# A change to a kernel

A Trainium2 kernel in Tile. Each change is traced through the code before it is run; then its result is given, and at the end why.

## The inputs

From the reference program:

~~~python
D_MODEL = 2048
BATCH = 1
SEQ = 256
DEPTH = 1
HEAD_DIM = 128
N_ATTN_HEADS = 8
ATTN_WIDTH = N_ATTN_HEADS * HEAD_DIM
N_CONV_GROUPS = 8
CONV_CH = N_CONV_GROUPS * HEAD_DIM
MIX_WIDTH = ATTN_WIDTH + CONV_CH
IN_COLS = 3 * ATTN_WIDTH + 2 * CONV_CH
CONV_K = 31
MOBA_BLOCK = 256
MOBA_TOPK = 3
Q_CHUNK = 128
D_FF = -(-8 * D_MODEL // (3 * 256)) * 256
N_MOD = 6
RMS_EPS = 1e-6
LN_EPS = 1e-5
NEG_INF = -1e30
CHUNK = 64
N_META = 16
D_ATTN = D_MODEL // 2
ATTN_HEADS = D_ATTN // HEAD_DIM
POOL_WINDOWS = (2, 4, 8, 16)
N_POOL_GROUPS = len(POOL_WINDOWS)
D_POOL = D_MODEL // 2
POOL_GROUP_DIM = D_POOL // N_POOL_GROUPS
D_FF_2 = 11 * D_MODEL // 4
CONV_WIDTH = 3
Q_BLOCK = 128
EPS = 1e-6
SPLIT_SIZES = (D_ATTN, D_ATTN, D_ATTN, ATTN_HEADS, D_POOL, D_MODEL, D_MODEL)
SPLIT_IDX = tuple(int(i) for i in np.cumsum(SPLIT_SIZES)[:-1])
D_IN = sum(SPLIT_SIZES)
F_OFF = 3 * D_ATTN
_drawn_inputs = setup_inputs
def setup_inputs(seed=0):
    out = dict(first_inputs(seed))
    for name, value in second_inputs(seed + 1).items():
        if name != "x":
            out[name + "_2"] = value
    return out
def setup_inputs(seed=0):
    import zlib
    import numpy as np
    out = dict(_drawn_inputs(seed))
    spreads = {}
    factors = {'mix_pre_g': 7.378,
     'mix_post_g': 7.185,
     'conv_b': 4.908,
     'conv_ln_g': 7.377,
     'conv_ln_b': 8.0,
     'ffn_pre_g': 5.957,
     'ffn_post_g': 7.903,
     'mix_pre_g_2': 3.217,
     'mix_post_g_2': 11.642,
     'ffn_pre_g_2': 9.057,
     'ffn_conv_b_2': 21.383,
     'ffn_post_g_2': 65.15}
    for name, (base, spread) in spreads.items():
        noise = np.random.default_rng([zlib.crc32(name.encode()), seed]).standard_normal(out[name].shape)
        drawn = base * np.exp(spread * noise) if base else spread * noise
        out[name] = __import__('jax').numpy.asarray(drawn.astype(out[name].dtype))
    for name, factor in factors.items():
        out[name] = (out[name] * factor).astype(out[name].dtype)
    return out
~~~

## The kernel

This version passes the check below.

~~~python
from contextlib import ExitStack
import concourse.bass as bass
import concourse.tile as tile
from concourse import mybir
from concourse._compat import with_exitstack
F32 = mybir.dt.float32
FR = mybir.dt.float32r
BF = mybir.dt.bfloat16
AF = mybir.ActivationFunctionType
ALU = mybir.AluOpType
AX = mybir.AxisListType
D = 2048
KT = D // 128
S = 256
H = 8
HD = 128
CK = 31
DFF = 5632
FT = DFF // 128
NM = 16
L2 = NM + S
SCALE = HD ** -0.5
RMS_EPS = 1e-6
LN_EPS = 1e-5
NEG = -1e30
KO1 = 6
KO2 = 6
THIRDS = ((0, 4), (4, 8), (8, 11))
def _columns(spec):
    off, at = 0, {}
    for name, n in spec:
        at[name] = slice(off, off + n)
        off += n
    return at, off
C1, NC1 = _columns((
    ("ident", 128), ("ada_b", 96), ("mix_pre", 16), ("mix_post", 16),
))
C2, NC2 = _columns((
    ("mask", L2), ("conv_w", 8 * CK), ("conv_b", 8), ("ln_g", 8), ("ln_b", 8),
    ("ffn_pre", 16), ("ffn_post", 16),
    ("mix_pre_2", 16), ("mix_post_2", 16), ("ffn_pre_2", 16),
    ("bq", 8), ("bk", 8), ("bv", 8), ("bu", 8), ("bga", 16), ("bgp", 16), ("bf", 1),
    ("pool_scale", 8), ("conv_w_2", 3 * 88), ("conv_b_2", 88), ("meta_last", 32), ("meta_mask", NM),
))
@with_exitstack
def tile_two_blocks(ctx: ExitStack, tc: tile.TileContext, x, c, col1, col2, meta_t, ada, w_in_ko, w_in_t,
                    w_v, w_out_1, ffn_ko_1, ffn_half_1, ffn_up_1, ffn_dn_1, w_in_ko_2, w_f_2, w_in_t_2, pool_w_2,
                    w_gates_2, w_po_2, w_out_2, post_rows_2, ffn_ko_2, ffn_up_2, ffn_dn_2, out):
    nc = tc.nc
    cst = ctx.enter_context(tc.tile_pool(name="cst", bufs=1))
    slab = ctx.enter_context(tc.tile_pool(name="slab", bufs=1))
    wp = ctx.enter_context(tc.tile_pool(name="wp", bufs=4))
    tp = ctx.enter_context(tc.tile_pool(name="tp", bufs=4))
    sp = ctx.enter_context(tc.tile_pool(name="sp", bufs=4))
    ps = ctx.enter_context(tc.tile_pool(name="ps", bufs=1, space=bass.MemoryType.PSUM))
    V, A, PE = nc.vector, nc.scalar, nc.tensor
    def acc():
        return ps.tile([128, 512], F32, name="acc", tag="acc", bufs=6)
    def small_ps():
        return ps.tile([128, 512], F32, name="sps", tag="sps", bufs=2)
    def tmp():
        return tp.tile([128, 512], F32, name="tmp", tag="tmp")
    def col(n=2):
        return sp.tile([128, n], F32, name=f"col{n}", tag=f"col{n}")
    def take(tag):
        return slab.tile([128, 4352], F32, name=tag, tag=tag)
    def view(t, k, n, off=0):
        return t[:, off:off + k * n].rearrange("p (k n) -> p k n", n=n)
    def raw(src, n):
        t = wp.tile([128, 2048], F32, name="raw", tag="raw")
        nc.sync.dma_start(t[:, :n], src)
        return t
    def split(src, n):
        hi = wp.tile([128, 1024], FR, name="whi", tag="whi", bufs=3)
        lo = wp.tile([128, 1024], FR, name="wlo", tag="wlo", bufs=3)
        A.copy(hi[:, :n], src)
        V.tensor_sub(lo[:, :n], src, hi[:, :n].bitcast(F32))
        return hi, lo
    def split_act(hi, lo, src):
        A.copy(hi.bitcast(FR), src)
        V.tensor_sub(lo.bitcast(FR), src, hi)
    def mm3(o, wh, wl, xh, xl, start, stop):
        PE.matmul(o, lhsT=wh, rhs=xh, start=start, stop=False)
        PE.matmul(o, lhsT=wh, rhs=xl, start=False, stop=False)
        PE.matmul(o, lhsT=wl, rhs=xh, start=False, stop=stop)
    bgq, debt = [], [0.0]
    def later(cost, f):
        bgq.append((cost, f))
    def bg(us):
        debt[0] = min(debt[0] + us, us) if not bgq else debt[0] + us
        while bgq and debt[0] > 0:
            cost, f = bgq.pop(0)
            debt[0] -= cost
            f()
    def bg_all():
        while bgq:
            bgq.pop(0)[1]()
        debt[0] = 0.0
    def gemm_t(o, src, xh, xl, k0=0, nk=16):
        r = raw(src, nk * 128)
        for h in range(0, nk, 8):
            hi, lo = split(r[:, h * 128:(h + 8) * 128], 1024)
            for i in range(8):
                k = k0 + h + i
                s = slice(i * 128, i * 128 + 128)
                mm3(o, hi[:, s], lo[:, s], xh(k), xl(k), h + i == 0, h + i == nk - 1)
    def gemm_t32(o, src, x):
        r = raw(src, 2048)
        for k in range(KT):
            PE.matmul(o, lhsT=r[:, k * 128:k * 128 + 128], rhs=x[:, k], start=k == 0, stop=k == KT - 1)
    def gemm_n(o0, o1, src, xh, xl, ks, start, stop):
        r = raw(src, 2048)
        for h in range(2):
            hi, lo = split(r[:, h * 1024:(h + 1) * 1024], 1024)
            for i in range(2):
                k = ks[2 * h + i]
                s = slice(i * 512, i * 512 + 512)
                st = start and h + i == 0
                sp_ = stop and h == 1 and i == 1
                for t, o in ((0, o0), (1, o1)):
                    q = slice(t * 128, t * 128 + 128)
                    PE.matmul(o, lhsT=xh(k)[:, q], rhs=hi[:, s], start=st, stop=False)
                    PE.matmul(o, lhsT=xh(k)[:, q], rhs=lo[:, s], start=False, stop=False)
                    PE.matmul(o, lhsT=xl(k)[:, q], rhs=hi[:, s], start=False, stop=sp_)
    k1 = cst.tile([128, NC1], F32, name="k1")
    k2 = cst.tile([128, NC2], F32, name="k2")
    X = cst.tile([128, 2, D], F32, name="X")
    cb = cst.tile([128, D], F32, name="cb")
    ones = cst.tile([128, 128], F32, name="ones")
    mean_c = cst.tile([128, 128], F32, name="mean_c")
    mhalf = cst.tile([128, 16], F32, name="mhalf")
    junk_v = cst.tile([128, 512], BF, name="junk_v")
    junk_a = cst.tile([128, 512], BF, name="junk_a")
    hm = cst.tile([128, KT, NM], F32, name="hm")
    crow = wp.tile([128, 2048], F32, name="raw", tag="raw")
    nc.sync.dma_start(crow[0:1], c)
    nc.sync.dma_start(k1, col1)
    for t in range(2):
        for h in range(2):
            nc.sync.dma_start(X[:, t, h * 1024:(h + 1) * 1024], x[t, :, h * 1024:(h + 1) * 1024])
    V.memset(ones, 1.0)
    V.memset(mean_c, 1.0 / 1024)
    nc.gpsimd.memset(mhalf, -0.5)
    ident = k1[:, C1["ident"]]
    def kc(name):
        return k1[:, C1[name]] if name in C1 else k2[:, C2[name]]
    ada_b = kc("ada_b").rearrange("p (m k) -> p m k", k=16)
    def rsqrt(o, ss, n, eps):
        m = col(16)
        w = ss.shape[1]
        V.tensor_scalar(m[:, :w], ss, 1.0 / n, eps, op0=ALU.mult, op1=ALU.add)
        nc.gpsimd.tensor_tensor(o, m[:, :w], mhalf[:, :w], op=ALU.pow)
    def diag(rs):
        d = tp.tile([128, 2, 128], F32, name="diag", tag="diag", bufs=2)
        for t in range(2):
            V.tensor_scalar(d[:, t], ident, rs[:, t:t + 1], None, op0=ALU.mult)
        return d
    def sumsq_x(ss):
        for t in range(2):
            for q in range(4):
                A.activation(junk_a, X[:, t, q * 512:(q + 1) * 512], AF.Square, accum_out=ss[:, t, q:q + 1])
    def rstd_of(ss, n=D):
        s2, rs = col(2), col(2)
        V.tensor_reduce(s2, ss, axis=AX.X, op=ALU.add)
        rsqrt(rs, s2, n, RMS_EPS)
        return rs
    def ss_tile():
        return sp.tile([128, 2, 4], F32, name="ss4", tag="ss4")
    def norm_t(d, k):
        p = small_ps()
        for t in range(2):
            PE.matmul(p[:, t * 128:t * 128 + 128], lhsT=X[:, t, k * 128:k * 128 + 128], rhs=d[:, t],
                      start=True, stop=True)
        return p[:, :256]
    def ada_acc(m, k, o):
        r = raw(ada[m, k], 2048)
        for q in range(4):
            s = slice(q * 512, q * 512 + 512)
            V.scalar_tensor_tensor(junk_v, r[:, s], 1.0, cb[:, s], op0=ALU.mult, op1=ALU.mult,
                                   accum_out=o[:, q:q + 1])
    def scale_shift(msc, msh, gname, k, s):
        a = sp.tile([128, 2, 4], F32, name="ada4", tag="ada4")
        def end():
            ada_acc(msh, k, a[:, 1])
            r = col(2)
            V.tensor_reduce(r, a, axis=AX.X, op=ALU.add)
            V.tensor_add(s[:, 1:2], r[:, 1:2], ada_b[:, msh, k:k + 1])
            V.tensor_add(r[:, 0:1], r[:, 0:1], ada_b[:, msc, k:k + 1])
            V.scalar_tensor_tensor(s[:, 0:1], r[:, 0:1], 1.0, kc(gname)[:, k:k + 1], op0=ALU.add, op1=ALU.mult)
        return (lambda: ada_acc(msc, k, a[:, 0])), end
    def scsh():
        return sp.tile([128, 2], F32, name="scsh", tag="scsh", bufs=18)
    def gain_rows(G, m, post):
        ga = sp.tile([128, KT, 4], F32, name="gacc", tag="gacc", bufs=1)
        gc = sp.tile([128, KT], F32, name="gcol", tag="gcol", bufs=1)
        def one(k):
            ada_acc(m, k, ga[:, k])
        def chunk(q):
            s = slice(4 * q, 4 * q + 4)
            V.tensor_reduce(gc[:, s], ga[:, s], axis=AX.X, op=ALU.add)
            V.tensor_add(gc[:, s], gc[:, s], ada_b[:, m, s])
            V.tensor_mul(gc[:, s], gc[:, s], kc(post)[:, s])
            rows_from(G, gc, q)
        for q in range(4):
            for k in range(4 * q, 4 * q + 4):
                later(2.5, lambda k=k: one(k))
            later(1.2, lambda q=q: chunk(q))
    def rows_from(G, gc, q):
        d4 = tmp()
        for i in range(4):
            V.tensor_scalar(d4[:, i * 128:i * 128 + 128], ident, gc[:, 4 * q + i:4 * q + i + 1], None, op0=ALU.mult)
        p = small_ps()
        PE.matmul(p, lhsT=ones, rhs=d4, start=True, stop=True)
        A.copy(G[:, q * 512:(q + 1) * 512], p)
    def residual(yg, ssy):
        rs = rstd_of(ssy)
        ssx = ss_tile()
        for t in range(2):
            for q in range(4):
                s = slice(q * 512, q * 512 + 512)
                V.scalar_tensor_tensor(X[:, t, s], yg[:, t, s], rs[:, t:t + 1], X[:, t, s],
                                       op0=ALU.mult, op1=ALU.add)
                A.activation(junk_a, X[:, t, s], AF.Square, accum_out=ssx[:, t, q:q + 1])
        return ssx
    ssx = ss_tile()
    sumsq_x(ssx)
    for q in range(4):
        p = small_ps()
        PE.matmul(p, lhsT=ones[0:1, :], rhs=crow[0:1, q * 512:(q + 1) * 512], start=True, stop=True)
        A.activation(cb[:, q * 512:(q + 1) * 512], p, AF.Silu)
    dg = diag(rstd_of(ssx))
    HA, HB = take("HA"), take("HB")
    hh, hl = view(HA, KT, 256), view(HB, KT, 256)
    Cb = take("C")
    h32 = view(Cb, KT, 256)
    Bb = take("B")
    upad = view(Bb, 8, 286)
    V.memset(upad[:, :, 0:30], 0.0)
    Ab = take("A")
    cy = view(Ab, 8, 256)
    vt = view(Ab, 2, 1024, 2048)
    def hhf(k):
        return hh[:, k].bitcast(FR)
    def hlf(k):
        return hl[:, k].bitcast(FR)
    def h_tile(k, s, dgt):
        p = norm_t(dgt, k)
        V.tensor_scalar(h32[:, k], p, s[:, 0:1], s[:, 1:2], op0=ALU.mult, op1=ALU.add)
        split_act(hh[:, k], hl[:, k], h32[:, k])
    def glu(i, p):
        sg = tmp()
        A.activation(sg[:, :256], p[:, 256:], AF.Sigmoid)
        V.tensor_mul(upad[:, i, 30:], sg[:, :256], p[:, :256])
    cw = kc("conv_w").rearrange("p (i k) -> p i k", k=CK)
    def conv_taps(i, t0, t1):
        for t in range(t0, t1):
            u = upad[:, i, t:t + 256]
            if t == 0:
                V.tensor_scalar(cy[:, i], u, cw[:, i, 0:1], kc("conv_b")[:, i:i + 1], op0=ALU.mult, op1=ALU.add)
            else:
                V.scalar_tensor_tensor(cy[:, i], u, cw[:, i, t:t + 1], cy[:, i], op0=ALU.mult, op1=ALU.add)
    def conv_queue(i):
        for t0 in range(0, CK, 8):
            later(3.1, lambda t0=t0: conv_taps(i, t0, min(CK, t0 + 8)))
    accs = [acc() for _ in range(KO1)]
    for k in range(KT):
        s = scsh()
        for f in scale_shift(1, 0, "mix_pre", k, s):
            f()
        if k == 0:
            nc.sync.dma_start(k2, col2)
        h_tile(k, s, dg)
        w = raw(w_in_ko[k], 12 * 128)
        for i in range(KO1):
            for g in range(2):
                o = (2 * i + g) * 128
                PE.matmul(accs[i][:, g * 256:g * 256 + 256], lhsT=w[:, o:o + 128], rhs=h32[:, k],
                          start=k == 0 and g == 0, stop=k == KT - 1 and g == 1)
    for i in range(KO1):
        glu(i, accs[i])
        conv_queue(i)
    for i in range(KO1, 8):
        p = acc()
        for g in range(2):
            gemm_t32(p[:, g * 256:g * 256 + 256], w_in_t[2 * (i - KO1) + g], h32)
            bg(6.0)
        glu(i, p)
        conv_queue(i)
    for n in range(2):
        o = [acc(), acc()]
        for kq in range(4):
            w = raw(w_v[n, kq], 2048)
            for i in range(4):
                k = 4 * kq + i
                for t in range(2):
                    PE.matmul(o[t], lhsT=h32[:, k, t * 128:t * 128 + 128], rhs=w[:, i * 512:i * 512 + 512],
                              start=k == 0, stop=k == KT - 1)
            bg(6.5)
        for t in range(2):
            A.copy(vt[:, t, n * 512:n * 512 + 512], o[t])
    mh, ml = {}, {}
    def mix_slabs():
        mh[0], ml[0] = view(take("C"), KT, 256), view(take("D"), KT, 256)
    def ln_mean():
        p = small_ps()
        for i in range(8):
            PE.matmul(p[:, :256], lhsT=mean_c, rhs=cy[:, i], start=i == 0, stop=i == 7)
        for i in range(8):
            V.tensor_sub(cy[:, i], cy[:, i], p[:, :256])
    def ln_rest():
        p = small_ps()
        for i in range(8):
            sq = tmp()
            A.activation(sq[:, :256], cy[:, i], AF.Square)
            for t in range(2):
                PE.matmul(p[:, t:t + 1], lhsT=sq[:, t * 128:t * 128 + 128], rhs=ones[:, 0:1],
                          start=i == 0 and t == 0, stop=i == 7 and t == 1)
        rs = col(2)
        rsqrt(rs, p[:, 0:2], 1024, LN_EPS)
        d = diag(rs)
        pb = small_ps()
        PE.matmul(pb[:, :256], lhsT=ones, rhs=d, start=True, stop=True)
        rb = tmp()
        A.copy(rb[:, :256], pb[:, :256])
        for i in range(8):
            t = tmp()
            V.tensor_mul(t[:, :256], cy[:, i], rb[:, :256])
            A.activation(t[:, 256:], t[:, :256], AF.Silu, scale=kc("ln_g")[:, i:i + 1], bias=kc("ln_b")[:, i:i + 1])
            split_act(mh[0][:, 8 + i], ml[0][:, 8 + i], t[:, 256:])
    mix_slabs()
    later(3.0, ln_mean)
    later(6.0, ln_rest)
    sc2 = [scsh() for _ in range(KT)]
    def sc2_queue(k):
        for f in scale_shift(4, 3, "ffn_pre", k, sc2[k]):
            later(2.6, f)
    for k in range(8):
        sc2_queue(k)
    mask = kc("mask")
    m1 = mask[:, 16:272]
    def softmax(s_ap, o_ap, msk, cq=None):
        n = s_ap.shape[0]
        if cq is None:
            V.scalar_tensor_tensor(o_ap, s_ap, SCALE, msk, op0=ALU.mult, op1=ALU.add)
        else:
            V.scalar_tensor_tensor(o_ap, s_ap, cq, msk, op0=ALU.add, op1=ALU.add)
        prob(o_ap, n)
    def prob(o_ap, n):
        mx, sm = col(1), col(1)
        mx, sm = mx[:n], sm[:n]
        V.tensor_reduce(mx, o_ap, axis=AX.X, op=ALU.max, negate=True)
        A.activation(o_ap, o_ap, AF.Exp, bias=mx, accum_out=sm)
        V.reciprocal(sm, sm)
        A.activation(o_ap, o_ap, AF.Copy, scale=sm)
    def attn_head(h, qt, kt):
        p = small_ps()
        PE.matmul(p[:, 0:128], lhsT=qt[:, 0:128], rhs=kt[:, 0:128], start=True, stop=True)
        PE.matmul(p[:, 128:384], lhsT=qt[:, 128:256], rhs=kt, start=True, stop=True)
        s = tmp()
        softmax(p[:, 0:128], s[:, 0:128], m1[:, 128:256])
        softmax(p[:, 128:384], s[:, 128:384], m1)
        pt = small_ps()
        for i in range(3):
            PE.transpose(pt[:, i * 128:i * 128 + 128], s[:, i * 128:i * 128 + 128], ident)
        pts = tmp()
        A.copy(pts[:, :384], pt[:, :384])
        po = small_ps()
        hs = slice(h * 128, h * 128 + 128)
        PE.matmul(po[:, 0:256], lhsT=vt[:, 0, hs], rhs=pts[:, 0:256], start=True, stop=False)
        PE.matmul(po[:, 128:256], lhsT=vt[:, 1, hs], rhs=pts[:, 256:384], start=False, stop=True)
        split_act(mh[0][:, h], ml[0][:, h], po[:, :256])
    qk = view(Bb, 8, 256, 8 * 286)
    for h in range(H):
        p = acc()
        j = 2 * (8 - KO1) + 2 * h
        for g in range(2):
            gemm_t(p[:, g * 256:g * 256 + 256], w_in_t[j + g], hhf, hlf)
            bg(2.4)
        qt, kt = qk[:, 2 * (h % 4)], qk[:, 2 * (h % 4) + 1]
        A.copy(qt, p[:, :256])
        A.copy(kt, p[:, 256:])
        attn_head(h, qt, kt)
    bg_all()
    y = view(take("A"), 2, D)
    G = take("B")
    gain_rows(G, 2, "mix_post")
    ssy = ss_tile()
    def mhf(k):
        return mh[0][:, k].bitcast(FR)
    def mlf(k):
        return ml[0][:, k].bitcast(FR)
    def y_out(y, G, o, t, n, ssy):
        s = slice(n * 512, n * 512 + 512)
        A.activation(junk_a, o, AF.Square, accum_out=ssy[:, t, n:n + 1])
        V.tensor_mul(y[:, t, s], o, G[:, s])
    for n in range(4):
        o = [acc(), acc()]
        order = (0, 2, 3, 1)
        for i, kq in enumerate(order):
            gemm_n(o[0], o[1], w_out_1[n, kq], mhf, mlf, range(4 * kq, 4 * kq + 4), i == 0, i == 3)
            bg(2.9)
        if n == 3:
            bg_all()
        for t in range(2):
            y_out(y, G, o[t], t, n, ssy)
    def down(src, ah, al, y, k0, k1, base, first, last, G, ssy, us=0.0):
        for n in range(4):
            o = [acc(), acc()]
            for kq in range(k0, k1):
                gemm_n(o[0], o[1], src[n, kq], ah, al, range(4 * kq - base, 4 * kq - base + 4), kq == k0, kq == k1 - 1)
                bg(us)
            s = slice(n * 512, n * 512 + 512)
            for t in range(2):
                if first:
                    A.copy(y[:, t, s], o[t])
                elif not last:
                    V.tensor_add(y[:, t, s], y[:, t, s], o[t])
                else:
                    V.tensor_add(y[:, t, s], y[:, t, s], o[t])
                    A.activation(junk_a, y[:, t, s], AF.Square, accum_out=ssy[:, t, n:n + 1])
                    V.tensor_mul(y[:, t, s], y[:, t, s], G[:, s])
    dg = diag(rstd_of(residual(y, ssy)))
    HA, HB = take("HA"), take("HB")
    hh, hl = view(HA, KT, 256), view(HB, KT, 256)
    def ffn_h1(k):
        p = norm_t(dg, k)
        t = tmp()
        V.tensor_scalar(t[:, :256], p, sc2[k][:, 0:1], sc2[k][:, 1:2], op0=ALU.mult, op1=ALU.add)
        split_act(hh[:, k], hl[:, k], t[:, :256])
    act = {}
    def actf(w):
        return lambda k: act[w][:, k].bitcast(FR)
    def swiglu(j, p, q=None):
        t = tmp()
        if q is not None:
            u = tmp()
            V.tensor_add(u, p, q)
            p = u
        A.activation(t[:, :256], p[:, :256], AF.Silu)
        V.tensor_mul(t[:, 256:], t[:, :256], p[:, 256:])
        split_act(act["h"][:, j], act["l"][:, j], t[:, 256:])
    def ahead(prod, ks, body, n=2):
        ks = list(ks)
        for k in ks[:n]:
            prod(k)
        for i, k in enumerate(ks):
            if i + n < len(ks):
                prod(ks[i + n])
            body(k)
    for k in range(8, KT):
        sc2_queue(k)
    part = [view(take(t), 8, 512) for t in ("A", "B")]
    act["h"], act["l"] = view(take("C"), 16, 256), view(take("D"), 16, 256)
    for half in range(2):
        ks = range(8 * half, 8 * half + 8)
        accs = [acc() for _ in range(KO1)]
        def body(k):
            r = raw(ffn_ko_1[k], 12 * 128)
            for h in range(2):
                hi, lo = split(r[:, h * 768:(h + 1) * 768], 768)
                for i in range(6):
                    g = i % 2
                    mm3(accs[3 * h + i // 2][:, g * 256:g * 256 + 256], hi[:, i * 128:i * 128 + 128],
                        lo[:, i * 128:i * 128 + 128], hhf(k), hlf(k), k == ks[0] and g == 0, k == ks[-1] and g == 1)
            if half == 0:
                bg(1.0)
        if half:
            bg_all()
        ahead(ffn_h1, ks, body)
        for j in range(16):
            if j < KO1:
                p = accs[j]
            else:
                p = acc()
                r = raw(ffn_half_1[half, j - KO1], 2048)
                for g in range(2):
                    hi, lo = split(r[:, g * 1024:(g + 1) * 1024], 1024)
                    for i, k in enumerate(ks):
                        mm3(p[:, g * 256:g * 256 + 256], hi[:, i * 128:i * 128 + 128], lo[:, i * 128:i * 128 + 128],
                            hhf(k), hlf(k), i == 0, i == 7)
                if half == 0:
                    bg(2.6)
            q = part[j // 8][:, j % 8]
            if half == 0:
                A.copy(q, p)
            else:
                swiglu(j, p, q)
    y = view(take("A"), 2, D)
    G = take("B")
    gain_rows(G, 5, "ffn_post")
    def meta():
        mt = tmp()
        nc.sync.dma_start(mt[:, :256], meta_t)
        sq = tmp()
        A.activation(sq[:, :256], mt[:, :256], AF.Square)
        p = small_ps()
        for k in range(KT):
            PE.matmul(p[:, 0:16], lhsT=ones, rhs=sq[:, k * 16:k * 16 + 16], start=k == 0, stop=k == KT - 1)
        rs = col(16)
        rsqrt(rs, p[:, 0:16], D, RMS_EPS)
        for k in range(KT):
            V.scalar_tensor_tensor(hm[:, k], mt[:, k * 16:k * 16 + 16], kc("mix_pre_2")[:, k:k + 1], rs,
                                   op0=ALU.mult, op1=ALU.mult)
    later(8.0, meta)
    ssy = ss_tile()
    for ti, (k0, k1_) in enumerate(THIRDS):
        if ti:
            act["h"], act["l"] = view(take("C"), 16, 256), view(take("D"), 16, 256)
            for j in range(4 * k0, 4 * k1_):
                p = acc()
                for g in range(2):
                    gemm_t(p[:, g * 256:g * 256 + 256], ffn_up_1[j - 16, g], hhf, hlf)
                    bg(2.0)
                swiglu(j - 4 * k0, p)
        down(ffn_dn_1, actf("h"), actf("l"), y, k0, k1_, 4 * k0, ti == 0, ti == 2, G, ssy, 2.0)
    bg_all()
    dg = diag(rstd_of(residual(y, ssy)))
    HA, HB = take("HA"), take("HB")
    hh, hl = view(HA, KT, L2), view(HB, KT, L2)
    A.copy(hh[:, :, 0:16].bitcast(FR), hm)
    V.tensor_sub(hl[:, :, 0:16].bitcast(FR), hm, hh[:, :, 0:16])
    gp2 = kc("mix_pre_2")
    def norm_split(k, p, g, hk, lk):
        A.activation(hk.bitcast(FR), p, AF.Copy, scale=g)
        V.scalar_tensor_tensor(lk.bitcast(FR), p, g, hk, op0=ALU.mult, op1=ALU.subtract)
    def from14(k):
        return hh[:, k, 14:].bitcast(FR)
    def from14l(k):
        return hl[:, k, 14:].bitcast(FR)
    ub = take("C")
    up2 = [view(ub, 2, 288), view(ub, 2, 288, 576)]
    pt2 = [view(ub, 2, 288, 1152), view(ub, 2, 288, 1728)]
    d32 = [view(ub, 2, 258, 2304), view(ub, 2, 258, 2820)]
    for i in range(2):
        V.memset(up2[i][:, :, 0:16], 0.0)
    Db = take("D")
    plh, pll = view(Db, 8, 258), view(Db, 8, 258, 2064)
    accs = [acc() for _ in range(KO2)]
    def body(k):
        r = raw(w_in_ko_2[k], 768)
        hi, lo = split(r[:, :768], 768)
        for i in range(KO2):
            mm3(accs[i][:, :L2], hi[:, i * 128:i * 128 + 128], lo[:, i * 128:i * 128 + 128], hhf(k), hlf(k),
                k == 0, k == KT - 1)
    ahead(lambda k: norm_split(k, norm_t(dg, k), gp2[:, k:k + 1], hh[:, k, 16:], hl[:, k, 16:]), range(KT), body)
    def u_out(i, p):
        A.activation(up2[(i // 2) % 2][:, i % 2, 16:], p[:, :L2], AF.Identity, bias=kc("bu")[:, i:i + 1])
    def pool_group(g):
        u = up2[g % 2]
        w, sh, v, cur = 2 << g, 1, 0, u
        n = 0
        while sh < w:
            v += sh
            nxt = pt2[n % 2]
            V.tensor_add(nxt[:, :, v:], cur[:, :, v:], cur[:, :, v - sh:288 - sh])
            cur, sh, n = nxt, 2 * sh, n + 1
        d = d32[g % 2]
        V.scalar_tensor_tensor(d, cur[:, :, 30:], 1.0 / w, u[:, :, 30:], op0=ALU.mult, op1=ALU.subtract)
        if w == 16:
            V.scalar_tensor_tensor(d[:, :, 0:1], cur[:, :, 30:31], 1.0 / 15, u[:, :, 30:31],
                                   op0=ALU.mult, op1=ALU.subtract)
        dh = dsplit[g % 2]
        split_act(dh[0], dh[1], d)
    dsb = take("A")
    dsplit = [(view(dsb, 2, 258), view(dsb, 2, 258, 516)), (view(dsb, 2, 258, 1032), view(dsb, 2, 258, 1548))]
    rw = raw(pool_w_2, 2048)
    def pool_mm(g, hi, lo):
        dh, dl = dsplit[g % 2]
        for n in range(2):
            p = acc()
            for k in range(2):
                o = ((g % 2) * 2 + k) * 256 + n * 128
                mm3(p[:, :258], hi[:, o:o + 128], lo[:, o:o + 128], dh[:, k].bitcast(FR), dl[:, k].bitcast(FR),
                    k == 0, k == 1)
            i = 2 * g + n
            norm_split(i, p[:, :258], kc("pool_scale")[:, i:i + 1], plh[:, i], pll[:, i])
    fb = view(take("B"), 2, 528)[0:8]
    ncT = sp.tile([8, L2], F32, name="ncT", tag="ncT", bufs=1)
    nck = sp.tile([128, 2, 8], F32, name="nck", tag="nck", bufs=1)
    V.memset(fb[:, :, 0:256], 0.0)
    def forget():
        p = acc()
        gemm_t(p[:, :L2], w_f_2, hhf, hlf)
        z, e = tmp()[0:8], tmp()[0:8]
        A.activation(z[:, :L2], p[0:8, :L2], AF.Identity, bias=kc("bf")[0:8])
        V.tensor_scalar(e[:, :L2], z[:, :L2], 0.0, None, op0=ALU.min)
        V.scalar_tensor_tensor(z[:, :L2], e[:, :L2], 2.0, z[:, :L2], op0=ALU.mult, op1=ALU.subtract)
        A.activation(z[:, :L2], z[:, :L2], AF.Exp)
        A.activation(z[:, :L2], z[:, :L2], AF.Ln, bias=1.0)
        V.tensor_sub(fb[:, 0, 256:], e[:, :L2], z[:, :L2])
        cur = 0
        for i in range(9):
            sh = 1 << i
            V.tensor_add(fb[:, 1 - cur, 256:], fb[:, cur, 256:], fb[:, cur, 256 - sh:528 - sh])
            cur = 1 - cur
        V.tensor_scalar(ncT, fb[:, cur, 256:], -1.0, None, op0=ALU.mult)
        q = small_ps()
        for t in range(2):
            PE.transpose(q[:, t * 8:t * 8 + 8], ncT[:, 16 + 128 * t:144 + 128 * t], ident[0:8, 0:8])
        A.activation(nck, q[:, 0:16], AF.Copy, scale=-1.0)
    for i in range(4):
        u_out(i, accs[i])
    pool_group(0)
    pool_group(1)
    forget()
    phi, plo = split(rw[:, 0:1024], 1024)
    pool_mm(0, phi, plo)
    pool_mm(1, phi, plo)
    for i in (4, 5):
        u_out(i, accs[i])
    pool_group(2)
    for i in (6, 7):
        p = acc()
        gemm_t(p[:, :L2], w_in_t_2[i - 6], hhf, hlf)
        u_out(i, p)
    pool_group(3)
    Bb = take("B")
    vk = view(Bb, 2, 1024)
    vm = Bb[0:16, 2048:3072]
    def v_out(h, p):
        t = tmp()
        A.activation(t[:, :L2], p[:, :L2], AF.Identity, bias=kc("bv")[:, h:h + 1])
        q = small_ps()
        for i in range(2):
            PE.transpose(q[:, i * 128:i * 128 + 128], t[:, 16 + 128 * i:144 + 128 * i], ident)
        PE.transpose(q[0:16, 256:384], t[:, 0:16], ident)
        hs = slice(h * 128, h * 128 + 128)
        A.copy(vk[:, :, hs], q[:, 0:256].rearrange("p (t d) -> p t d", d=128))
        A.copy(vm[:, hs], q[0:16, 256:384])
    phi2, plo2 = split(rw[:, 1024:2048], 1024)
    pool_mm(2, phi2, plo2)
    for h in range(H):
        p = acc()
        gemm_t(p[:, :L2], w_in_t_2[2 + h], hhf, hlf)
        v_out(h, p)
        if h == 0:
            pool_mm(3, phi2, plo2)
    qkb = take("A")
    q2, kk2 = view(qkb, 8, L2), view(qkb, 8, L2, 8 * L2)
    bqs = sp.tile([128, 8], F32, name="bqs", tag="bqs", bufs=1)
    V.tensor_scalar(bqs, kc("bq"), SCALE, None, op0=ALU.mult)
    ath_b = take("C")
    ath, atl = view(ath_b, 8, 258), view(ath_b, 8, 258, 2064)
    def attn_head_2(h):
        p = small_ps()
        sel = ident[0:8, h:h + 1].to_broadcast([8, 128])
        PE.matmul(p[:, 0:144], lhsT=sel, rhs=ncT[:, 0:144], start=True, stop=False)
        PE.matmul(p[:, 0:144], lhsT=q2[:, h, 16:144], rhs=kk2[:, h, 0:144], start=False, stop=True)
        PE.matmul(p[:, 144:416], lhsT=sel, rhs=ncT, start=True, stop=False)
        PE.matmul(p[:, 144:416], lhsT=q2[:, h, 144:272], rhs=kk2[:, h], start=False, stop=True)
        s = tmp()
        softmax(p[:, 0:144], s[:, 0:144], mask[:, 128:272], nck[:, 0, h:h + 1])
        softmax(p[:, 144:416], s[:, 144:416], mask, nck[:, 1, h:h + 1])
        pt = small_ps()
        PE.transpose(pt[:, 0:128], s[:, 16:144], ident)
        PE.transpose(pt[:, 128:256], s[:, 160:288], ident)
        PE.transpose(pt[:, 256:384], s[:, 288:416], ident)
        pts = tmp()
        A.copy(pts[:, :384], pt[:, :384])
        pm = small_ps()
        PE.transpose(pm[0:16, 0:128], s[:, 0:16], ident)
        PE.transpose(pm[0:16, 128:256], s[:, 144:160], ident)
        pms = tmp()
        A.copy(pms[0:16, :256], pm[0:16, :256])
        po = small_ps()
        hs = slice(h * 128, h * 128 + 128)
        PE.matmul(po[:, 0:256], lhsT=vk[:, 0, hs], rhs=pts[:, 0:256], start=True, stop=False)
        PE.matmul(po[:, 0:256], lhsT=vm[:, hs], rhs=pms[0:16, 0:256], start=False, stop=False)
        PE.matmul(po[:, 128:256], lhsT=vk[:, 1, hs], rhs=pts[:, 256:384], start=False, stop=True)
        split_act(ath[:, h, 2:], atl[:, h, 2:], po[:, :256])
    def attn_meta():
        p = small_ps()
        for h in range(H):
            PE.matmul(p[0:16, 2 * h:2 * h + 2], lhsT=kk2[:, h, 0:16], rhs=q2[:, h, 14:16], start=True, stop=True)
        cd = sp.tile([8, 8, 2], F32, name="cd", tag="cd", bufs=1)
        for t in range(2):
            V.tensor_scalar(cd[:, :, t], ident[0:8, 0:8], ncT[:, 14 + t:15 + t], -1.0, op0=ALU.mult, op1=ALU.mult)
        PE.matmul(p[0:16, 16:32], lhsT=ones[0:8, 0:16], rhs=cd, start=True, stop=True)
        PE.transpose(p[0:16, 32:40], ncT[:, 0:16], ident[0:8, 0:8])
        t = tmp()[0:16]
        V.tensor_copy(t[:, 0:40], p[0:16, 0:40])
        s3 = t[:, 0:16].rearrange("p (h t) -> p h t", t=2)
        V.tensor_add(t[:, 16:32], t[:, 0:16], t[:, 16:32])
        V.tensor_add(s3, t[:, 16:32].rearrange("p (h t) -> p h t", t=2),
                     t[:, 32:40].rearrange("p (h o) -> p h o", o=1).to_broadcast([16, 8, 2]))
        q = small_ps()
        PE.transpose(q[0:16, 0:16], t[:, 0:16], ident[0:16, 0:16])
        s = tmp()[0:16]
        V.tensor_add(s[:, 0:16], q[0:16, 0:16], kc("meta_mask")[0:16])
        prob(s[:, 0:16], 16)
        PE.transpose(q[0:16, 16:32], s[:, 0:16], ident[0:16, 0:16])
        V.tensor_copy(t[:, 48:64], q[0:16, 16:32])
        po = small_ps()
        for h in range(H):
            PE.matmul(po[:, 2 * h:2 * h + 2], lhsT=vm[:, h * 128:h * 128 + 128], rhs=t[:, 48 + 2 * h:50 + 2 * h],
                      start=True, stop=True)
        split_act(ath[:, :, 0:2], atl[:, :, 0:2], po[:, 0:16].rearrange("p (h t) -> p h t", t=2))
    for h in range(H):
        p = acc()
        gemm_t(p[:, :L2], w_in_t_2[10 + 2 * h], hhf, hlf)
        A.activation(q2[:, h], p[:, :L2], AF.Identity, bias=bqs[:, h:h + 1], scale=SCALE)
        p = acc()
        gemm_t(p[:, :L2], w_in_t_2[11 + 2 * h], hhf, hlf)
        A.activation(kk2[:, h], p[:, :L2], AF.Identity, bias=kc("bk")[:, h:h + 1])
        attn_head_2(h)
    attn_meta()
    mA, mB = view(take("A"), KT, 258), view(take("B"), KT, 258)
    def plane(t):
        return lambda k: t[:, k].bitcast(FR)
    for n in range(KT):
        pa, pp = acc(), acc()
        gemm_t(pa[:, :258], w_gates_2[n, 0], from14, from14l)
        ga = tmp()
        A.activation(ga[:, :258], pa[:, :258], AF.Sigmoid, bias=kc("bga")[:, n:n + 1])
        gemm_t(pp[:, :258], w_gates_2[n, 1], from14, from14l)
        gp = tmp()
        A.activation(gp[:, :258], pp[:, :258], AF.Sigmoid, bias=kc("bgp")[:, n:n + 1])
        r = raw(w_po_2[n], 2048)
        for half, (g, xh, xl) in enumerate(((gp, plh, pll), (ga, ath, atl))):
            p = acc()
            hi, lo = split(r[:, half * 1024:half * 1024 + 1024], 1024)
            for k in range(8):
                s = slice(k * 128, k * 128 + 128)
                mm3(p[:, :258], hi[:, s], lo[:, s], xh[:, k].bitcast(FR), xl[:, k].bitcast(FR), k == 0, k == 7)
            V.tensor_mul(g[:, :258], g[:, :258], p[:, :258])
        V.tensor_add(ga[:, :258], ga[:, :258], gp[:, :258])
        split_act(mA[:, n], mB[:, n], ga[:, :258])
    G = take("HA")
    nc.sync.dma_start(G[:, :D], bass.AP(tensor=post_rows_2.tensor, offset=post_rows_2.offset, ap=[[0, 128], [1, D]]))
    y = view(take("D"), 2, D)
    ym = sp.tile([128, KT, 2], F32, name="ym", tag="ym", bufs=1)
    ssy = ss_tile()
    for n in range(KT):
        p = acc()
        gemm_t(p[:, :258], w_out_2[n], plane(mA), plane(mB))
        t = tmp()
        A.copy(t[:, :256], p[:, 2:258])
        V.tensor_copy(ym[:, n], p[:, 0:2])
        if n % 4 == 0:
            pq = [small_ps(), small_ps()]
        s = slice((n % 4) * 128, (n % 4) * 128 + 128)
        for i in range(2):
            PE.transpose(pq[i][:, s], t[:, i * 128:i * 128 + 128], ident)
        if n % 4 == 3:
            for i in range(2):
                y_out(y, G, pq[i], i, n // 4, ssy)
    def col_rms(src):
        sq = sp.tile([128, 2, KT], F32, name="sq2", tag="sq2", bufs=1)
        s2 = col(2)
        V.tensor_mul(sq, src.rearrange("p k t -> p t k"), src.rearrange("p k t -> p t k"))
        V.tensor_reduce(s2, sq, axis=AX.X, op=ALU.add)
        p = small_ps()
        PE.matmul(p[:, 0:2], lhsT=ones, rhs=s2, start=True, stop=True)
        rs = col(2)
        rsqrt(rs, p[:, 0:2], D, RMS_EPS)
        return rs.rearrange("p (o t) -> p o t", o=1).to_broadcast([128, KT, 2])
    def gcol(name):
        return kc(name).rearrange("p (k o) -> p k o", o=1).to_broadcast([128, KT, 2])
    rs = col_rms(ym)
    V.tensor_mul(ym, ym, rs)
    V.tensor_mul(ym, ym, gcol("mix_post_2"))
    V.tensor_add(ym, ym, kc("meta_last").rearrange("p (k t) -> p k t", t=2))
    rs = col_rms(ym)
    V.tensor_mul(ym, ym, rs)
    V.tensor_mul(ym, ym, gcol("ffn_pre_2"))
    dg = diag(rstd_of(residual(y, ssy)))
    HA, HB = take("HA"), take("HB")
    hh, hl = view(HA, KT, 258), view(HB, KT, 258)
    split_act(hh[:, :, 0:2], hl[:, :, 0:2], ym)
    fp2 = kc("ffn_pre_2")
    cw2 = kc("conv_w_2").rearrange("p (j k) -> p j k", k=3)
    def conv3(o, p, j):
        A.activation(o, p[:, 0:256], AF.Identity, scale=cw2[:, j, 0:1], bias=kc("conv_b_2")[:, j:j + 1])
        V.scalar_tensor_tensor(o, p[:, 1:257], cw2[:, j, 1:2], o, op0=ALU.mult, op1=ALU.add)
        V.scalar_tensor_tensor(o, p[:, 2:258], cw2[:, j, 2:3], o, op0=ALU.mult, op1=ALU.add)
    def geglu(j, slot, pg, pv):
        t = tmp()
        conv3(t[:, :256], pg, j)
        A.activation(t[:, :256], t[:, :256], AF.Gelu_apprx_tanh)
        conv3(t[:, 256:], pv, FT + j)
        V.tensor_mul(t[:, 256:], t[:, 256:], t[:, :256])
        split_act(act["h"][:, slot], act["l"][:, slot], t[:, 256:])
    accs = [acc() for _ in range(KO2)]
    def body(k):
        r = raw(ffn_ko_2[k], 768)
        hi, lo = split(r[:, :768], 768)
        for i in range(KO2):
            mm3(accs[i][:, :258], hi[:, i * 128:i * 128 + 128], lo[:, i * 128:i * 128 + 128], hhf(k), hlf(k),
                k == 0, k == KT - 1)
    ahead(lambda k: norm_split(k, norm_t(dg, k), fp2[:, k:k + 1], hh[:, k, 2:], hl[:, k, 2:]), range(KT), body)
    y = view(take("C"), 2, D)
    G = take("D")
    nc.sync.dma_start(G[:, :D], bass.AP(tensor=post_rows_2.tensor, offset=post_rows_2.offset + D, ap=[[0, 128], [1, D]]))
    ssy = ss_tile()
    for ti, (k0, k1_) in enumerate(THIRDS):
        act["h"], act["l"] = view(take("A"), 16, 256), view(take("B"), 16, 256)
        for j in range(4 * k0, 4 * k1_):
            if j < KO2 // 2:
                pg, pv = accs[2 * j], accs[2 * j + 1]
            else:
                pg, pv = acc(), acc()
                gemm_t(pg[:, :258], ffn_up_2[j - KO2 // 2, 0], hhf, hlf)
                gemm_t(pv[:, :258], ffn_up_2[j - KO2 // 2, 1], hhf, hlf)
            geglu(j, j - 4 * k0, pg, pv)
        down(ffn_dn_2, actf("h"), actf("l"), y, k0, k1_, 4 * k0, ti == 0, ti == 2, G, ssy)
    rs = rstd_of(ssy)
    for t in range(2):
        for q in range(2):
            s = slice(q * 1024, q * 1024 + 1024)
            V.scalar_tensor_tensor(X[:, t, s], y[:, t, s], rs[:, t:t + 1], X[:, t, s], op0=ALU.mult, op1=ALU.add)
            nc.sync.dma_start(out[t, :, s], X[:, t, s])
def _stationary(w):
    k, n = w.shape
    return w.reshape(k // 128, 128, n // 128, 128).transpose(2, 1, 0, 3)
def _moving(w):
    k, n = w.shape
    return w.reshape(k // 512, 4, 128, n // 512, 512).transpose(3, 0, 2, 1, 4)
def _cols(v):
    return v.reshape(-1, 128).T
def _layout(a):
    import numpy as np
    def z(*shape):
        return np.zeros(shape, np.float32)
    o = {}
    o["x"] = a["x"].reshape(2, 128, D)
    o["c"] = a["c"].reshape(1, D)
    mask = np.where(np.arange(L2)[None, :] - 144 <= np.arange(128)[:, None], 0.0, NEG).astype(np.float32)
    b2 = a["b_in_2"][0]
    mm = z(128, NM)
    mm[0:16:2, 15] = NEG
    bf = z(128, 1)
    bf[:H, 0] = b2[3072:3080]
    vals = {
        "ident": np.eye(128, dtype=np.float32), "ada_b": _cols(a["ada_b"][0]),
        "mix_pre": _cols(a["mix_pre_g"][0]), "mix_post": _cols(a["mix_post_g"][0]),
        "mask": mask,
        "conv_w": a["conv_w"][0].reshape(CK, 8, 128).transpose(2, 1, 0).reshape(128, -1),
        "conv_b": _cols(a["conv_b"][0]), "ln_g": _cols(a["conv_ln_g"][0]), "ln_b": _cols(a["conv_ln_b"][0]),
        "ffn_pre": _cols(a["ffn_pre_g"][0]), "ffn_post": _cols(a["ffn_post_g"][0]),
        "mix_pre_2": _cols(a["mix_pre_g_2"][0]), "mix_post_2": _cols(a["mix_post_g_2"][0]),
        "ffn_pre_2": _cols(a["ffn_pre_g_2"][0]),
        "bq": _cols(b2[0:1024]), "bk": _cols(b2[1024:2048]), "bv": _cols(b2[2048:3072]),
        "bu": _cols(b2[3080:4104]), "bga": _cols(b2[4104:6152]), "bgp": _cols(b2[6152:8200]), "bf": bf,
        "pool_scale": _cols(a["pool_scale_2"][0]),
        "conv_w_2": a["ffn_conv_w_2"][0].reshape(3, 88, 128).transpose(2, 1, 0).reshape(128, -1),
        "conv_b_2": _cols(a["ffn_conv_b_2"][0]),
        "meta_mask": mm,
        "meta_last": a["meta_tokens_2"][14:16].reshape(2, KT, 128).transpose(2, 1, 0).reshape(128, -1),
    }
    o["col1"] = np.concatenate([vals[n] for n in C1], axis=1)
    o["col2"] = np.concatenate([vals[n] for n in C2], axis=1)
    o["meta_t"] = a["meta_tokens_2"].reshape(NM, KT, 128).transpose(2, 1, 0).reshape(128, -1)
    o["ada"] = a["ada_w"][0].reshape(D, 6, KT, 128).transpose(1, 2, 3, 0)
    w = _stationary(a["w_in"][0])
    wq, wk, wa, wg = w[0:8], w[8:16], w[24:32], w[32:40]
    ag = np.stack([wa, wg], axis=1)
    o["w_in_ko"] = ag[:KO1].transpose(3, 2, 0, 1, 4).reshape(KT, 128, -1)
    qk = np.stack([wq, wk], axis=1)
    o["w_in_t"] = np.concatenate([ag[KO1:].reshape(-1, 128, D), qk.reshape(-1, 128, D)])
    o["w_v"] = _moving(a["w_in"][0][:, 2048:3072]).reshape(2, 4, 128, 2048)
    o["w_out_1"] = _moving(a["w_out"][0]).reshape(4, 4, 128, 2048)
    gu = np.stack([_stationary(a["w_gate"][0]), _stationary(a["w_up"][0])], axis=1)
    o["ffn_ko_1"] = gu[:KO1].transpose(3, 2, 0, 1, 4).reshape(KT, 128, -1)
    o["ffn_half_1"] = gu[KO1:16].reshape(16 - KO1, 2, 128, 2, 8, 128).transpose(3, 0, 2, 1, 4, 5).reshape(2, 16 - KO1, 128, 2048)
    o["ffn_up_1"] = gu[16:].reshape(FT - 16, 2, 128, 2048)
    o["ffn_dn_1"] = _moving(a["w_down"][0]).reshape(4, 11, 128, 2048)
    w2 = a["w_in_2"][0]
    u = _stationary(w2[:, 3080:4104])
    o["w_in_ko_2"] = u[:KO2].transpose(2, 1, 0, 3).reshape(KT, 128, -1)
    f = z(D, 128)
    f[:, :H] = w2[:, 3072:3080]
    o["w_f_2"] = _stationary(f).reshape(128, 2048)
    q, k, v = (_stationary(w2[:, i * 1024:(i + 1) * 1024]).reshape(8, 128, 2048) for i in range(3))
    o["w_in_t_2"] = np.concatenate([u[KO2:].reshape(-1, 128, 2048), v, np.stack([q, k], axis=1).reshape(16, 128, 2048)])
    o["pool_w_2"] = a["pool_w_2"][0].reshape(4, 2, 128, 256).transpose(2, 0, 1, 3).reshape(128, 2048)
    ga, gp = (_stationary(w2[:, i:i + D]).reshape(KT, 128, 2048) for i in (4104, 6152))
    o["w_gates_2"] = np.stack([ga, gp], axis=1)
    ao, po = (_stationary(a[n][0]).reshape(KT, 128, 1024) for n in ("w_attn_o_2", "w_pool_o_2"))
    o["w_po_2"] = np.concatenate([po, ao], axis=2)
    o["w_out_2"] = _stationary(a["w_out_2"][0]).reshape(KT, 128, 2048)
    o["post_rows_2"] = np.stack([a["mix_post_g_2"][0], a["ffn_post_g_2"][0]])
    up = _stationary(a["w_ffn_up_2"][0])
    gv = np.stack([up[:FT], up[FT:]], axis=1)
    o["ffn_ko_2"] = gv[:KO2 // 2].transpose(3, 2, 0, 1, 4).reshape(KT, 128, -1)
    o["ffn_up_2"] = gv[KO2 // 2:].reshape(FT - KO2 // 2, 2, 128, 2048)
    o["ffn_dn_2"] = _moving(a["w_ffn_down_2"][0]).reshape(4, 11, 128, 2048)
    return o
_INS = ["x", "c", "col1", "col2", "meta_t", "ada", "w_in_ko", "w_in_t", "w_v", "w_out_1", "ffn_ko_1", "ffn_half_1", "ffn_up_1",
        "ffn_dn_1", "w_in_ko_2", "w_f_2", "w_in_t_2", "pool_w_2", "w_gates_2", "w_po_2", "w_out_2", "post_rows_2",
        "ffn_ko_2", "ffn_up_2", "ffn_dn_2"]
_OUTS = [((2, 128, D), "float32")]
def kernel(**inputs):
    import numpy as _np
    import concourse.bacc as _bacc
    import concourse.tile as _tile
    from concourse import mybir as _mybir
    from concourse.bass_utils import run_bass_kernel_spmd as _run
    laid = _layout({k: _np.asarray(v) for k, v in inputs.items()})
    nc = _bacc.Bacc("TRN2", target_bir_lowering=False, num_devices=1)
    arrays, args = {}, []
    for name in _INS:
        a = _np.ascontiguousarray(laid[name])
        arrays[f"in_{name}_dram"] = a
        args.append(nc.dram_tensor(f"in_{name}_dram", a.shape, _mybir.dt.from_np(a.dtype), kind="ExternalInput").ap())
    for i, (shape, dtype) in enumerate(_OUTS):
        dt = _mybir.dt.from_np(_np.dtype(dtype))
        args.append(nc.dram_tensor(f"out_{i}_dram", shape, dt, kind="ExternalOutput").ap())
    with _tile.TileContext(nc) as tc:
        tile_two_blocks(tc, *args)
    r = _run(nc, [arrays], core_ids=[0])
    return r.results[0]["out_0_dram"].reshape(1, S, D)
~~~

## The check

Each version is built for the chip and then run in the instruction-level simulator with its race detector on. The run must end, and the outputs must be finite and agree with the reference within bounds. A version can fail by a data race, a semaphore race, a deadlock, NaN or inf, wrong values, a read of memory that it has not written, or a refusal by the build. The simulator fills memory that was never written with NaN and refuses most reads of bytes that still belong to an earlier tile. Tile gives a tile its slot at its first write; tiles of one tag take their slots in the order in which the code first writes them, while other ready work may be reordered; a deadlock over slots is found when the kernel is built. The race detector takes semaphore waits and drains, with what follows from them, as order. Queue order serves between TensorE's matmuls and transposes, except in the row-tile case below; on another engine it does not order a compute instruction's write after an earlier compute instruction's read, whatever the distance. It also counts as data races, when nothing orders them, two engines on one PSUM bank and 32-partition quadrant, reads included; two matmuls from different row tiles of one tiling mode into one bank and quadrant; and two Pool instructions in which different Q7 cores both read or both write the same 16 partitions, the cores being counted from each operand's start partition. A wait on an engine's compute instruction covers its earlier compute instructions. Most reads of SBUF or PSUM bytes last written under another tensor's name are refused, padding included.

## Change 1, to the kernel above

~~~diff
--- before.py
+++ after.py
@@ -25,6 +25,8 @@
 NEG = -1e30
 KO1 = 6
 KO2 = 6
+QKB = 3.0
+WOB = 2.9
 THIRDS = ((0, 4), (4, 8), (8, 11))
 def _columns(spec):
     off, at = 0, {}
@@ -331,9 +333,12 @@
     later(3.0, ln_mean)
     later(6.0, ln_rest)
     sc2 = [scsh() for _ in range(KT)]
+    have = []
     def sc2_queue(k):
-        for f in scale_shift(4, 3, "ffn_pre", k, sc2[k]):
-            later(2.6, f)
+        a, b = scale_shift(4, 3, "ffn_pre", k, sc2[k])
+        later(2.6, a)
+        later(2.6, b)
+        later(0.0, lambda: have.append(k))
     for k in range(8):
         sc2_queue(k)
     mask = kc("mask")
@@ -375,15 +380,18 @@
         j = 2 * (8 - KO1) + 2 * h
         for g in range(2):
             gemm_t(p[:, g * 256:g * 256 + 256], w_in_t[j + g], hhf, hlf)
-            bg(2.4)
+            bg(QKB)
         qt, kt = qk[:, 2 * (h % 4)], qk[:, 2 * (h % 4) + 1]
         A.copy(qt, p[:, :256])
         A.copy(kt, p[:, 256:])
         attn_head(h, qt, kt)
-    bg_all()
+    while len(bgq) > 24:
+        bgq.pop(0)[1]()
+    left, bgq[:] = bgq[:], []
     y = view(take("A"), 2, D)
     G = take("B")
     gain_rows(G, 2, "mix_post")
+    bgq += left
     ssy = ss_tile()
     def mhf(k):
         return mh[0][:, k].bitcast(FR)
@@ -398,9 +406,7 @@
         order = (0, 2, 3, 1)
         for i, kq in enumerate(order):
             gemm_n(o[0], o[1], w_out_1[n, kq], mhf, mlf, range(4 * kq, 4 * kq + 4), i == 0, i == 3)
-            bg(2.9)
-        if n == 3:
-            bg_all()
+            bg(WOB)
         for t in range(2):
             y_out(y, G, o[t], t, n, ssy)
     def down(src, ah, al, y, k0, k1, base, first, last, G, ssy, us=0.0):
@@ -423,6 +429,8 @@
     HA, HB = take("HA"), take("HB")
     hh, hl = view(HA, KT, 256), view(HB, KT, 256)
     def ffn_h1(k):
+        while k not in have:
+            bgq.pop(0)[1]()
         p = norm_t(dg, k)
         t = tmp()
         V.tensor_scalar(t[:, :256], p, sc2[k][:, 0:1], sc2[k][:, 1:2], op0=ALU.mult, op1=ALU.add)
@@ -464,8 +472,6 @@
                         lo[:, i * 128:i * 128 + 128], hhf(k), hlf(k), k == ks[0] and g == 0, k == ks[-1] and g == 1)
             if half == 0:
                 bg(1.0)
-        if half:
-            bg_all()
         ahead(ffn_h1, ks, body)
         for j in range(16):
             if j < KO1:
~~~

### Trace

1. The diff, hunk by hunk.
   - Constants `QKB = 3.0` and `WOB = 2.9` are added.
   - `sc2_queue` now queues three entries per k: two closures at 2.6 each and `have.append(k)` at 0.0. It touches tags `ada4` and `scsh`.
   - In the q/k loop `bg(2.4)` becomes `bg(QKB)`. The `bg_all()` after it becomes a drain down to 24 entries. The rest is set aside in `left`, `gain_rows` is queued first, and then `bgq += left`. This touches slabs A and B.
   - In the w_out loop `bg(2.9)` becomes `bg(WOB)`, and the `bg_all()` at `n == 3` goes.
   - `ffn_h1` pops the queue until `k in have`.
   - The `if half: bg_all()` before `ahead` goes.

2. Does the drain to 24 finish everything that uses the old slabs A and B? The queue order is 32 conv entries (8 channels, with t0 = 0, 8, 16, 24), then `ln_mean`, `ln_rest`, then 8 * 3 = 24 entries of sc2. With at most 24 left, only sc2 entries remain. The readers of `cy` and `upad`, and the writers of `mh[0][:, 8 + i]`, are therefore all emitted before `y = view(take("A"), 2, D)` and before the w_out matmuls. This closes by the count 24 = 8 * 3.

3. What is `debt[0]` when the w_out loop begins? The old `bg_all()` ended with `debt[0] = 0.0`; the new drain has no such line. The value must be counted.
   - Supply before the q/k loop: channels 6 and 7 give 4 * 6.0 = 24, and the v loop gives 8 * 6.5 = 52, for a total of 76. The first `bg` finds 24 conv entries (74.4), and 8 more follow, so the queue never empties and the `min` branch is never taken.
   - Entries are popped while debt is above 0, so 25 conv entries go (77.5). Debt is 76 - 77.5 = -1.5.
   - The q/k loop supplies 16 * 3.0 = 48, for a total of 124.
   - Cumulative costs: conv 99.2, `ln_mean` 102.2, `ln_rest` 108.2, sc2 k=0 113.4, k=1 118.6, k=2 123.8.
   - At 123.8 debt is still +0.2. The zero-cost `have.append(2)` is popped, then the first closure of k=3, reaching 126.4.
   - The loop ends with debt = 124 - 126.4 = -2.4. Entries popped from sc2: 3 * 3 + 1 = 10, so 14 are left. The `while len(bgq) > 24` loop does nothing.

4. Does -2.4 matter to the w_out loop? `gain_rows` queues, for each q, four `one(k)` at 2.5 and then `chunk(q)` at 1.2. `chunk(q)` alone writes the rows, by `A.copy(G[:, q * 512:(q + 1) * 512], p)` in `rows_from`. The reader is `V.tensor_mul(y[:, t, s], o, G[:, s])` in `y_out`, called for n right after four `bg(WOB)`. So `chunk(0)` must be popped within the first four calls.
   - Call 1: -2.4 + 2.9 = 0.5, pop `one(0)`, debt -2.0.
   - Call 2: 0.9, pop `one(1)`, debt -1.6.
   - Call 3: 1.3, pop `one(2)`, debt -1.2.
   - Call 4: 1.7, pop `one(3)`, debt -0.8. The loop stops.
   `chunk(0)` is still in the queue when `y_out(y, G, o[0], 0, 0, ssy)` is emitted.

5. Cross-check with the old start of 0. Call 1: 2.9, 0.4, -2.1 (two pops). Call 2: 0.8, -1.7. Call 3: 1.2, -1.3, with all four `one` entries done. Call 4: 1.6, pop `chunk(0)`, 0.4, pop `one(4)`, -2.1. So the chunk was emitted in time, and the same arithmetic explains why the old version was right. The margin was 11.6 against 10.0, that is 1.6, and a start of -2.4 exceeds it.

6. Could something else have written G[:, 0:512] under that name? `G = take("B")` is a fresh tile of tag B. Between that line and the first `y_out` the only instructions on it would come from `rows_from`. The earlier holder of the slot is `Bb`, with `upad` and `qk`, a different tile. The DMA into a G tile belongs to the second block. Nothing writes this G before the read. Nor can the scheduler mend it: dependences follow program order, so the later chunk is a write after this read, not a producer of it.

7. The later trips. For n=1 the net supply is 23.2 - 2.4 = 20.8, while `chunk(1)` needs more than 11.2 + 10.0 = 21.2, so it is late too. For n=2 it is 32.4 against a threshold of 32.4, a tie decided by rounding. For n=3 it is 44.0 against 43.6, so `chunk(3)` is popped and the 20 gain entries are done. The removed `if n == 3: bg_all()` is therefore harmless in itself for chunk 3, and the certain faults lie at n=0 and n=1, with the tie at n=2 left open.

8. Is the sc2 remainder sound? The `ada4` tile of k=3 has its `a[:, 0]` half written before the w_out loop and its other half later. Its slot stays held meanwhile; `ada4` has 4 buffers and the tiles are first written in queue order k=3, 4, ..., so each `end()` follows its own first half. `scsh` has 18 buffers for 16 tiles. The gain accumulators `gacc` and `gcol` have one buffer each, and the next `gain_rows` comes after the FFN halves. This closes.

9. Does `while k not in have: bgq.pop(0)[1]()` ever pop an empty list or come late? k=0..2 are in `have` already. k=3..7 are in `left`, and 8..15 are queued by `for k in range(8, KT)` before the first `ahead`. The queue is FIFO and each `have.append(k)` follows its two closures, so `norm_t` and the read of `sc2[k]` come after the writes. In the second half k=8..15 are produced on demand, which replaces the removed `bg_all()`. After k=15 nothing of sc2 is left, so the next `gain_rows(G, 5, ...)` starts on a clear queue. This closes.

10. Does the second gain set have the same fault? Its G is read only at `ti == 2`. The `down` at ti=0 alone supplies 16 * 2.0 = 32, and the 28 up-projection tiles give 56 * 2.0 more, against 44.8 for the set. This closes.

11. Weighing. The fault at w_out n=0 is met first and is certain on every schedule, since it is fixed by Python arithmetic while instructions are emitted: a VectorE multiply takes G columns 0 to 511 from a slab tile that no instruction has written. Those bytes are either unwritten for G or still those of the former tag B tile, which the check refuses. Whether the tool stops at build for a tile read before its first write, or in the simulator at the read, the nature is the same. Wrong values would need the read to be let through, and a wait cycle is less likely, because no producer exists to wait for. The forecast is a read of memory not written under its own name.

Verdict before the run: it reads memory that it has not written, or goes out of bounds (chance of passing: 3 in 100).

### Result

The version read memory that it had not written, or went out of bounds.

~~~text
RuntimeError: Attempt to read data for sbuf tensor B_2563 (id: 328) accessed memory that's potentially conflicting with
  - B_126 (line 68, id: 25)
~~~

## Trying a fix

Steps 3, 4 and 7 already found this fault: `B_2563` is likely the fresh `G = take("B")`, and `B_126`, id 25, likely `Bb`. Losing the reset in `bg_all()` carries -2.4 forward, delaying `chunk(0)` and `chunk(1)`. Resetting where `left` is split off covers every n.

~~~diff
--- before.py
+++ after.py
@@ -389,4 +389,5 @@
         bgq.pop(0)[1]()
     left, bgq[:] = bgq[:], []
+    debt[0] = 0.0
     y = view(take("A"), 2, D)
     G = take("B")
~~~

From 0, supply reaches 11.6, 23.2, 34.8 and 46.4 before the four reads; the chunks need more than 10.0, 21.2, 32.4 and 43.6. Margins of at least 1.6 leave rounding no part. All 20 gain entries precede the next use of slab B. The sc2 remainder keeps its order and is drawn by `ffn_h1`; `ada4` and `scsh` counts do not change. A second fault hidden behind the first, in the held `ada4` tile or the later pops, remains a small risk. Chance of passing: 90 in 100.

The patched version passed the check.

The run confirms that clearing the carried balance cures the fault; it was not run on a chip. `QKB`, `WOB`, the partial drain and `ffn_h1`'s on-demand pops remain; only the negative balance is given up. The pass does not prove each hunk alone. The sc2 remainder is not drawn by `ffn_h1` alone, as was said before the run: in the last w_out call the 1.6 left after the gain entries already pays for the second closure of k=3, and the `bg` calls of half 0 pop more of it. The order still rests on the printed costs: a test before `y_out` that `chunk(n)` has been popped, like the one on `have`, would remove that dependence.

## Why change 1 failed

The deciding rule, from the check, is that most reads of SBUF or PSUM bytes last written under another tensor's name are refused, as is this VectorE multiply's read of `G`. The removed `bg_all()` had both emptied the queue and set `debt[0] = 0.0`; starting from that zero protected the rows of `G`. A chip (not run) would be harmed too: the code puts the gain rows after their reader, so y is scaled by stale data.

The trace in hindsight. Steps 3 and 4 decided it and recount correctly; step 6 foresaw the old tag B tile. Step 9 is false in one place: "In the second half k=8..15 are produced on demand". In the failing version -0.8 is left after w_out, and `bg(1.0)` and `bg(2.6)` in half 0 supply 34, which pays for one closure each of k=3 and k=6, all the entries of k=8 to 12 and the first closure of k=13. Only the rest of k=13, with k=14 and k=15, is left to the `while` in the second half; the closing holds regardless. The result settles the step 11 doubt: the read is refused in the simulator, as a read of bytes that still belong to the former tag B tile. The late `chunk(1)` of step 7 recounts correctly but the message does not show it; by the arithmetic the patched version has no late chunk.

To carry over. When a flush that also resets a work-budget counter is replaced by a partial drain, recount the carried balance and check that each queued producer is emitted before the fixed place of its reader.
